# A change to a kernel

A Trainium2 kernel in Tile for eight cores. Each change is traced through the code before it is run; then its result is given, and at the end why.

## The inputs

From the reference program:

~~~python
D_MODEL = 1024
BATCH = 1
SEQ = 1024
DEPTH = 1
DEC_BATCH = 1
DEC_SEQ = 1024
PAST_LEN = 128
HEAD_DIM = 64
A_GROUPS = ((128, 1), (512, 4), (2048, 16))
A_HEADS_PER_GROUP = 4
A_HEADS = A_HEADS_PER_GROUP * len(A_GROUPS)
A_WIDTH = A_HEADS * HEAD_DIM
A_OUT = A_HEADS_PER_GROUP * HEAD_DIM
A_QBLOCK = 64
B_HEADS = 8
B_WIDTH = B_HEADS * HEAD_DIM
GRID_W = 64
NA_ROWS = 8
NA_COLS = 16
NA_QROWS = 8
NA_QCOLS = 16
ROPE_THETA = 500000.0
ROPE_DIMS = HEAD_DIM // 4
D_FF = 4 * D_MODEL
IN_COLS = 3 * A_WIDTH + 3 * B_WIDTH + 2 * D_MODEL
LN_EPS = 1e-5
DEEPNORM_ALPHA = (2.0 * DEPTH) ** 0.25
DEEPNORM_BETA = (8.0 * DEPTH) ** -0.25
NEG_INF = -1e30
kernel_name = "hybrid_dilated_neighbourhood_encoder"
_drawn_inputs = setup_float32
def setup_float32(seed: int = 0) -> dict:
    key = jax.random.key(0)
    ks = jax.random.split(key, 16)
    def nrm(k, shape, scale):
        return jax.random.normal(k, shape, jnp.float32) * scale
    return {
        'x_prompt': nrm(ks[0], (BATCH, SEQ, D_MODEL), 1.0),
        'x_sample': nrm(ks[1], (DEC_BATCH, DEC_SEQ, D_MODEL), 1.0),
        'w_in': nrm(ks[2], (DEPTH, D_MODEL, IN_COLS), D_MODEL ** -0.5),
        'b_gate': nrm(ks[3], (DEPTH, 2, D_MODEL), 0.1),
        'w_branch_a': nrm(ks[4], (DEPTH, A_OUT, D_MODEL), A_OUT ** -0.5),
        'w_branch_b': nrm(ks[5], (DEPTH, B_WIDTH, D_MODEL), B_WIDTH ** -0.5),
        'w_out': nrm(ks[6], (DEPTH, D_MODEL, D_MODEL), DEEPNORM_BETA * D_MODEL ** -0.5),
        'rel_pos_bias': nrm(ks[7], (DEPTH, B_HEADS, 2 * NA_ROWS - 1, 2 * NA_COLS - 1), 0.1),
        'ln1_g': 1.0 + nrm(ks[8], (DEPTH, D_MODEL), 0.02),
        'ln1_b': nrm(ks[9], (DEPTH, D_MODEL), 0.02),
        'w_ff1': nrm(ks[10], (DEPTH, D_MODEL, D_FF), D_MODEL ** -0.5),
        'b_ff1': nrm(ks[11], (DEPTH, D_FF), 0.02),
        'w_ff2': nrm(ks[12], (DEPTH, D_FF, D_MODEL), DEEPNORM_BETA * D_FF ** -0.5),
        'b_ff2': nrm(ks[13], (DEPTH, D_MODEL), 0.02),
        'ln2_g': 1.0 + nrm(ks[14], (DEPTH, D_MODEL), 0.02),
        'ln2_b': nrm(ks[15], (DEPTH, D_MODEL), 0.02),
    }
def setup_float32(seed=0):
    import zlib
    import numpy as np
    out = dict(_drawn_inputs(seed))
    spreads = {}
    factors = {'b_gate': 25.655,
     'rel_pos_bias': 8.0,
     'ln1_g': 7.681,
     'ln1_b': 7.326,
     'b_ff1': 19.572,
     'b_ff2': 120.487,
     'ln2_g': 24.19,
     'ln2_b': 23.892}
    for name, (base, spread) in spreads.items():
        noise = np.random.default_rng([zlib.crc32(name.encode()), seed]).standard_normal(out[name].shape)
        drawn = base * np.exp(spread * noise) if base else spread * noise
        out[name] = jnp.asarray(drawn.astype(out[name].dtype))
    for name, factor in factors.items():
        out[name] = (out[name] * factor).astype(out[name].dtype)
    return out
def setup_inputs():
    return {k: jnp.asarray(v).astype(jnp.bfloat16) for k, v in setup_float32(0).items()}
~~~

## The kernel

This version passes the check below.

~~~python
import numpy as np
import concourse.bass as bass
from concourse import mybir
from concourse.kernels.custom_comms.operand import get_peer_info
from concourse.libnrt import PhysicalAddress, logical_to_physical_core_id
BF = mybir.dt.bfloat16
F32 = mybir.dt.float32
ACT = mybir.ActivationFunctionType
ALU = mybir.AluOpType
NEG = -1e30
ALPHA = 2.0 ** 0.25
EPS = 1e-5
RG = [list(range(8))]
PW = 48
FA = 102
def input_shard_spec():
    return {}
def _np_bf16(a):
    import ml_dtypes
    return np.ascontiguousarray(np.asarray(a, dtype=np.float32).astype(ml_dtypes.bfloat16))
CCOLS = [(0, 23), (8, 31), (24, 31), (40, 24)]
CLO = [8, 0, 0, 0]
def _consts():
    half = 8
    inv = 500000.0 ** (-np.arange(half, dtype=np.float64) / half)
    ang = np.arange(1024, dtype=np.float64)[None, :] * inv[:, None]
    C = np.ones((128, 1024))
    S = np.zeros((128, 1024))
    for b in (0, 64):
        C[b:b + 8] = np.cos(ang)
        C[b + 8:b + 16] = np.cos(ang)
        S[b:b + 8] = -np.sin(ang)
        S[b + 8:b + 16] = np.sin(ang)
    rope = np.concatenate([C, S], 1)
    ident = np.eye(128)
    R = np.zeros((128, 128))
    for b in (0, 64):
        for i in range(8):
            R[b + i + 8, b + i] = 1
            R[b + i, b + i + 8] = 1
    p = np.arange(128)[:, None]
    kk = np.arange(256)[None, :]
    m0 = np.where(np.abs(kk - 64 - p) <= 64, 0, NEG)
    m1a = np.where(np.abs(kk - p) <= 64, 0, NEG)
    m1b = np.where(np.abs(kk - 128 - p) <= 64, 0, NEG)
    k1 = np.arange(128)[None, :]
    m2 = np.where((k1 % 2) == (p % 2), 0, NEG)
    small = np.concatenate([ident, R, m0, m1a, m1b, m2, ident[::-1]], 1)
    mb = []
    for Rr in range(2):
        for Cc in range(4):
            r = 8 * Rr + p // 16
            c = 16 * Cc + p % 16
            c0, n = CCOLS[Cc]
            kr = (4 * Rr + np.arange(12))[None, :, None]
            kc = (c0 + np.arange(n))[None, None, :]
            wr = np.clip(r - 4, 0, 8)[:, :, None]
            wc = np.clip(c - 8, 0, 48)[:, :, None]
            ok = (kr >= wr) & (kr < wr + 8) & (kc >= wc) & (kc < wc + 16)
            mb.append(np.where(ok, 0, NEG).reshape(128, -1))
    maskb = np.concatenate(mb, 1)
    return _np_bf16(rope), _np_bf16(small), _np_bf16(maskb)
def kernel(tc, ins, outs):
    nc = tc.nc
    rope_c, small_c, maskb_c = _consts()
    rope_d = nc.inline_tensor(rope_c, name="rope_c")
    small_d = nc.inline_tensor(small_c, name="small_c")
    maskb_d = nc.inline_tensor(maskb_c, name="maskb_c")
    TB = maskb_c.shape[1]
    pid = nc.partition_id()
    j = pid % 4
    win = ins["w_in"][0].rearrange("(k p) f -> p k f", p=128)
    stgA = nc.dram_tensor("stgA", [1024, FA], F32)
    stgB = nc.dram_tensor("stgB", [1024, 128], BF)
    rbA = nc.dram_tensor("rbA", [8, 128, FA], F32)
    rbB = nc.dram_tensor("rbB", [8, 128, 128], BF)
    vbd = nc.dram_tensor("vbd", [1024, 128], BF)
    rpbd = nc.dram_tensor("rpbd", [2, 24 * PW], BF)
    from contextlib import ExitStack
    es = ExitStack()
    with es:
        P = es.enter_context(tc.tile_pool(name="persist", bufs=1))
        PS = es.enter_context(tc.tile_pool(name="ps", bufs=1, space=bass.MemoryType.PSUM))
        def ps_mm(shape, dt=F32):
            return PS.tile(shape, dt, tag="mm", name="mm", bufs=2)
        def ps_s(shape, dt=F32):
            return PS.tile(shape, dt, tag="s", name="s", bufs=3)
        def ps_t(shape, dt=BF):
            return PS.tile(shape, dt, tag="t", name="t", bufs=2)
        def ps_v(shape, dt=F32):
            return PS.tile(shape, dt, tag="v", name="v", bufs=1)
        small = P.tile([128, 1280], BF, name="small")
        xown = P.tile([128, 2, 1024], BF, name="xown")
        vecs = P.tile([128, 64], F32, name="vecs")
        hb = P.tile([128, 16], F32, name="hb")
        x1T = P.tile([128, 8, 256], BF, name="x1T")
        halfc = P.tile([128, 1], F32, name="halfc")
        ident = small[:, 0:128]
        Rm = small[:, 128:256]
        m0 = small[:, 256:512]
        m1 = [small[:, 512:768], small[:, 768:1024]]
        m2 = small[:, 1024:1152]
        J = small[:, 1152:1280]
        M = es.enter_context(tc.tile_pool(name="mid", bufs=1))
        KB = 1024
        wout = M.tile([128, 8, 1024], BF, name="wout", offset=0)
        mergedT = M.tile([128, 8, 256], BF, name="mergedT", offset=16 * KB)
        wbr = M.tile([128, 6, 1024], BF, name="wbr", offset=20 * KB)
        attnT = M.tile([128, 6, 256], BF, name="attnT", offset=32 * KB)
        sg = M.tile([128, 8, 512], BF, name="sg", offset=35 * KB)
        E = ExitStack()
        EP = E.enter_context(tc.tile_pool(name="early", bufs=1))
        WX = E.enter_context(tc.tile_pool(name="wgx", bufs=1))
        E1 = ExitStack()
        EA = E1.enter_context(tc.tile_pool(name="early1", bufs=1, side="right"))
        xs = WX.tile([128, 8, 1024], BF, name="xs", offset=0)
        xT = EA.tile([128, 8, 1024], BF, name="xT")
        wqkv = EA.tile([128, 8, 960], BF, name="wqkv")
        rope = EA.tile([128, 2048], BF, name="rope")
        maskb = EA.tile([128, TB], BF, name="maskb")
        Eb = EA.tile([128, 2, 16 * PW], BF, name="Eb")
        Er = EA.tile([128, 2, 16 * PW], BF, name="Er")
        rp = EA.tile([2, 24, PW], BF, name="rp")
        vBn = EA.tile([128, 8, 128], BF, name="vBn")
        xoT = EP.tile([128, 8, 256], BF, name="xoT")
        Tb = EP.tile([128, 2, TB], BF, name="Tb")
        vecr = EP.tile([64, 128], BF, name="vecr")
        q01 = EP.tile([128, 1024], BF, name="q01")
        k01 = EP.tile([128, 1024], BF, name="k01")
        q2 = EP.tile([64, 1024], BF, name="q2")
        k2 = EP.tile([64, 1024], BF, name="k2")
        qB = EP.tile([128, 1024], BF, name="qB")
        kB = EP.tile([128, 1024], BF, name="kB")
        vg0 = EP.tile([128, 9, 64], BF, name="vg0")
        vg1 = EP.tile([128, 8, 64], BF, name="vg1")
        vg2 = EP.tile([128, 8, 64], BF, name="vg2")
        vB = EP.tile([128, 16, 128], BF, name="vB")
        oA = [EP.tile([128, 8, 34], F32, name=f"oA{g}") for g in range(3)]
        oB = EP.tile([128, 8, 128], BF, name="oB")
        rA = EP.tile([128, 8, FA], F32, name="rA")
        rB = EP.tile([128, 8, 128], BF, name="rB")
        def et(shape, dt, tag, bufs=2):
            return EP.tile(shape, dt, tag=tag, name=tag, bufs=bufs)
        es.enter_context(tc.manual_schedule(engines={mybir.EngineType.SP, mybir.EngineType.PE}))
        nc.vector.memset(rp[:], 0.0)
        nc.scalar.dma_start(rp[:, 4:19, 8:39], ins["rel_pos_bias"][0, bass.ds(j * 2, 2), :, :])
        nc.scalar.dma_start(rpbd[:, :], rp[:].rearrange("h a b -> h (a b)"))
        for h in range(2):
            src = bass.AP(rpbd, h * 24 * PW, [[PW, 8], [1, 16], [1, 16 * PW]])
            nc.scalar.dma_start(Er[:, h, :], src)
        if True:
            def ldx(t):
                sl = slice(t * 256, (t + 1) * 256)
                nc.sync.dma_start(xs[:, 2 * t:2 * t + 2, :], ins["x_prompt"][0, sl, :].rearrange("(a p) f -> p a f", p=128),
                                  cond=pid < 4)
                nc.gpsimd.dma_start(xs[:, 2 * t:2 * t + 2, :], ins["x_sample"][0, sl, :].rearrange("(a p) f -> p a f", p=128),
                                    cond=pid > 3)
            def ldq(a, off, n, step, w):
                for i in range(n):
                    nc.sync.dma_start(wqkv[:, :, a + i * w:a + (i + 1) * w], win[:, :, bass.ds(j * w + off + i * step, w)])
            nc.sync.dma_start(small[:, 0:256], small_d[:, 0:256])
            nc.sync.dma_start(rope[:], rope_d[:, :])
            ldx(0)
            ldx(1)
            ldq(0, 0, 2, 256, 64)
            ldq(128, 768, 2, 256, 64)
            ldx(2)
            ldx(3)
            ldq(256, 512, 2, 768, 64)
            ldq(640, 1536, 3, 256, 64)
            nc.sync.dma_start(small[:, 256:1280], small_d[:, 256:1280])
            ldq(384, 2304, 2, 512, 128)
            ldq(832, 3328, 1, 512, 128)
            nc.sync.dma_start(xown[:, 0, :], ins["x_prompt"][0, bass.ds(pid * 128, 128), :])
            nc.sync.dma_start(xown[:, 1, :], ins["x_sample"][0, bass.ds(pid * 128, 128), :])
            nc.sync.dma_start(vecr[0:16, :], ins["b_gate"][0].rearrange("g (k p) -> (g k) p", p=128))
            nc.sync.dma_start(vecr[16:24, :], ins["ln1_g"][0].rearrange("(k p) -> k p", p=128))
            nc.sync.dma_start(vecr[24:32, :], ins["ln1_b"][0].rearrange("(k p) -> k p", p=128))
            nc.sync.dma_start(vecr[32:64, :], ins["b_ff1"][0].rearrange("(k p) -> k p", p=128))
            nc.sync.dma_start(maskb[:], maskb_d[:, :])
            wg = [WX.tile([128, 2048], BF, name=f"wg{k}", offset=k * 4 * KB) for k in range(8)]
            for k in range(8):
                nc.sync.dma_start(wg[k][:], win[:, k, 3840:5888])
            nc.sync.dma_start(wbr[:, 0:2, :], ins["w_branch_a"][0].rearrange("(k p) f -> p k f", p=128))
            nc.sync.dma_start(wbr[:, 2:6, :], ins["w_branch_b"][0].rearrange("(k p) f -> p k f", p=128))
            nc.sync.dma_start(wout[:], ins["w_out"][0].rearrange("(k p) f -> p k f", p=128))
        cp = [nc.vector.tensor_copy, nc.scalar.copy]
        def xtr(t):
            pts = [ps_mm([128, 4, 128], BF), ps_t([128, 4, 128], BF)]
            for hh in range(2):
                for k in range(4):
                    kk = 4 * hh + k
                    nc.tensor.transpose(pts[hh][:, k, :], xs[:, t, kk * 128:(kk + 1) * 128], ident)
                cp[hh](xT[:, 4 * hh:4 * hh + 4, t * 128:(t + 1) * 128], pts[hh][:])
        def proj1(a, evac, hf):
            ps = ps_mm([128, 512])
            for k in range(8):
                nc.tensor.matmul(ps[:], wqkv[:, k, a:a + 128], xT[:, k, hf * 512:(hf + 1) * 512],
                                 start=(k == 0), stop=(k == 7))
                if k == 4:
                    flush()
            evac(ps, hf)
        pend = []
        def flush():
            while pend:
                pend.pop(0)[1]()
        def rope_evac(dsts):
            def f(ps, hf):
                sl = slice(hf * 512, (hf + 1) * 512)
                raw = EA.tile([128, 512], BF, tag="raw", name="raw", bufs=2)
                nc.scalar.copy(raw[:], ps[:])
                pend.append([0, lambda: rest(raw, hf, sl)])
            def rest(raw, hf, sl):
                rot = ps_s([128, 512])
                nc.tensor.matmul(rot[:], Rm, raw[:], start=True, stop=True)
                t1 = EA.tile([128, 512], BF, tag="t1", name="t1", bufs=2)
                nc.vector.tensor_mul(t1[:], raw[:], rope[:, hf * 512:(hf + 1) * 512])
                t2 = EA.tile([128, 512], BF, tag="t2", name="t2", bufs=2)
                nc.vector.tensor_mul(t2[:], rot[:], rope[:, 1024 + hf * 512:1024 + (hf + 1) * 512])
                for (p0, n, dst) in dsts:
                    nc.vector.tensor_add(dst[0:n, sl], t1[p0:p0 + n, :], t2[p0:p0 + n, :])
            return f
        def copy_evac(dst, eng):
            def f(ps, hf):
                eng(dst[:, hf * 512:(hf + 1) * 512], ps[:])
            return f
        for hf in range(2):
            for t in range(4 * hf, 4 * hf + 4):
                xtr(t)
                if t == 4:
                    flush()
            proj1(0, rope_evac([(0, 128, q01)]), hf)
            proj1(128, rope_evac([(0, 128, k01)]), hf)
        def vchunk(ps_ap, lhs, a, n):
            for k in range(8):
                nc.tensor.matmul(ps_ap, lhs(k), wqkv[:, k, a:a + n], start=(k == 0), stop=(k == 7))
        psv = ps_mm([128, 8, 64])
        for i in range(1, 8):
            o = 64 + 128 * (i - 1)
            vchunk(psv[:, i, :], lambda k: xT[:, k, o:o + 128], 640, 64)
            if i == 4:
                flush()
        nc.vector.tensor_copy(vg0[:, 1:8, :], psv[:, 1:8, :])
        psv = ps_mm([64, 2, 64])
        for i, o in ((0, 0), (1, 960)):
            vchunk(psv[:, i, :], lambda k: xT[:, k, o:o + 64], 640, 64)
        nc.vector.tensor_copy(vg0[0:64, 0:9:8, :], psv[:])
        def f_v(dst, view, a):
            psv = ps_mm([128, 8, 64])
            for i in range(8):
                for k in range(8):
                    nc.tensor.matmul(psv[:, i, :], view(i, k), wqkv[:, k, a:a + 64], start=(k == 0), stop=(k == 7))
                    if k % 4 == 3:
                        yield 140
            nc.vector.tensor_copy(dst[:], psv[:])
        def f_proj(a, evac):
            for hf in range(2):
                ps = ps_mm([128, 512])
                for k in range(8):
                    nc.tensor.matmul(ps[:], wqkv[:, k, a:a + 128], xT[:, k, hf * 512:(hf + 1) * 512],
                                     start=(k == 0), stop=(k == 7))
                    yield 263
                evac(ps, hf)
        def q_evac(ps, hf):
            for Cc in range(4):
                nc.scalar.copy(qB[:, (hf * 4 + Cc) * 128:(hf * 4 + Cc + 1) * 128].rearrange("p (r c) -> p r c", c=16),
                               ps[:].rearrange("p (r c) -> p r c", c=64)[:, :, 16 * Cc:16 * Cc + 16])
        def f_vB():
            for hf in range(2):
                psv = ps_mm([128, 4, 128])
                for t in range(4):
                    for k in range(8):
                        nc.tensor.matmul(psv[:, t, :], xT[:, k, (hf * 4 + t) * 128:(hf * 4 + t + 1) * 128],
                                         wqkv[:, k, 832:960], start=(k == 0), stop=(k == 7))
                        if k % 4 == 3:
                            yield 280
                nc.vector.tensor_copy(vBn[:, hf * 4:hf * 4 + 4, :], psv[:])
            nc.sync.dma_start(vbd[:, :].rearrange("(t p) f -> p t f", p=128), vBn[:])
            for half in range(4):
                for Cc in range(4):
                    c0, n = CCOLS[Cc]
                    nc.sync.dma_start(vB[0:4 * n, half * 4 + Cc, :],
                                      vbd[:, :].rearrange("(r c) f -> r c f", c=64)[4 * half:4 * half + 4, c0:c0 + n, :])
        offs = {}
        off = 0
        for Rr in range(2):
            for Cc in range(4):
                offs[(Rr, Cc)] = off
                off += 12 * CCOLS[Cc][1]
        def f_bias():
            for h in range(2):
                for q in range(2):
                    ps = ps_mm([128, 8 * PW])
                    nc.tensor.matmul(ps[:], J, Er[:, h, q * 8 * PW:(q + 1) * 8 * PW], start=True, stop=True)
                    nc.scalar.mul(Eb[:, h, q * 8 * PW:(q + 1) * 8 * PW], ps[:], 8.0)
                    yield 200
            for Rr in range(2):
                for Cc in range(4):
                    c0, n = CCOLS[Cc]
                    off = offs[(Rr, Cc)]
                    for h in range(2):
                        ev = Eb[:, h, :].rearrange("p (a b) -> p a b", b=PW)
                        ev = ev[:, 4 - 4 * Rr:16 - 4 * Rr, CLO[Cc]:CLO[Cc] + n]
                        nc.gpsimd.tensor_add(Tb[:, h, off:off + 12 * n].rearrange("p (a b) -> p a b", b=n), ev,
                                             maskb[:, off:off + 12 * n].rearrange("p (a b) -> p a b", b=n))
        def f_xo():
            pvv = ps_t([128, 64], BF)
            nc.tensor.transpose(pvv[:], vecr[:], ident[0:64, 0:64])
            nc.vector.tensor_copy(vecs[:], pvv[:])
            nc.vector.tensor_scalar(hb[:], vecs[:, 0:16], 0.5, None, ALU.mult)
            for s in range(2):
                pt = ps_mm([128, 8, 128], BF)
                for k in range(8):
                    nc.tensor.transpose(pt[:, k, :], xown[:, s, k * 128:(k + 1) * 128], ident)
                    if k % 4 == 3:
                        yield 280
                nc.vector.tensor_copy(xoT[:, :, s * 128:(s + 1) * 128], pt[:])
        def f_gates():
            for f in range(8):
                ps = ps_mm([128, 512])
                th = et([128, 512], BF, "thm", 2)
                for g in range(2):
                    for k in range(8):
                        nc.tensor.matmul(ps[:, g * 256:(g + 1) * 256], wg[k][:, g * 1024 + f * 128:g * 1024 + (f + 1) * 128],
                                         xoT[:, k, :], start=(k == 0), stop=(k == 7))
                        if k % 2 == 1:
                            yield 270
                for g in range(2):
                    nc.scalar.activation(th[:, g * 256:(g + 1) * 256], ps[:, g * 256:(g + 1) * 256], ACT.Tanh,
                                         bias=hb[:, g * 8 + f:g * 8 + f + 1], scale=0.5)
                nc.vector.tensor_scalar(sg[:, f, :], th[:], 0.5, 0.5, ALU.mult, ALU.add)
        fillers = [
            ("vg1", f_v(vg1, lambda i, k: xT[:, k, :].rearrange("p (s r) -> p r s", r=4)[:, i // 2, 128 * (i % 2):128 * (i % 2) + 128], 704)),
            ("qk2", f_proj(256, rope_evac([(0, 64, q2), (64, 64, k2)]))),
            ("vB", f_vB()),
            ("vg2", f_v(vg2, lambda i, k: xT[:, k, :].rearrange("p (m r) -> p r m", r=8)[:, i, :], 768)),
            ("bias", f_bias()),
            ("qB", f_proj(384, q_evac)),
            ("kB", f_proj(512, copy_evac(kB, nc.scalar.copy))),
            ("xo", f_xo()),
            ("gates", f_gates()),
        ]
        done = set()
        credit = [0.0]
        def step():
            name, gen = fillers[0]
            try:
                c = next(gen)
                for p in pend:
                    p[0] += 1
                while pend and pend[0][0] > 3:
                    pend.pop(0)[1]()
                return c
            except StopIteration:
                done.add(name)
                fillers.pop(0)
                return 0
        def fill(ns):
            credit[0] += ns
            while fillers and credit[0] > 0:
                credit[0] -= step()
        def require(*names):
            while not all(n in done for n in names):
                step()
            if names:
                flush()
        def block(q, k, mask, nk, chunks, fin, den, alt=False):
            c = {}
            def s1():
                ps = ps_s([128, nk])
                nc.tensor.matmul(ps[:], q(), k(), start=True, stop=True)
                st = ps
                negm = et([128, 1], F32, "negm", 4)[:, 0:1] if den is None else den[0]
                nc.vector.tensor_tensor_reduce(out=st[:, 0:nk], in0=ps[:], in1=mask, scale=-0.125, scalar=3e38,
                                               op0=ALU.add, op1=ALU.min, accum_out=negm)
                pb = et([128, 384], BF, "pb", 3)
                d = et([128, 1], F32, "den", 4)[:, 0:1] if den is None else den[1]
                nc.scalar.activation(pb[:, 0:nk], st[:, 0:nk], ACT.Exp, scale=-1.0, bias=negm, accum_out=d)
                c["pb"], c["d"] = pb, d
            def s2():
                pb = c["pb"]
                pt = ps_t([128, 3, 128], BF)
                ptb = et([128, 3, 128], BF, "ptb", 3)
                cpy = nc.scalar.copy if alt else nc.vector.tensor_copy
                o = 0
                for ci, (n, v) in enumerate(chunks):
                    nc.tensor.transpose(pt[0:n, ci, :], pb[:, o:o + n], ident)
                    o += n
                if all(ch[0] == chunks[0][0] for ch in chunks):
                    n = chunks[0][0]
                    cpy(ptb[0:n, 0:len(chunks), :], pt[0:n, 0:len(chunks), :])
                else:
                    for ci, (n, v) in enumerate(chunks):
                        cpy(ptb[0:n, ci, :], pt[0:n, ci, :])
                c["ptb"] = ptb
            def s3():
                pv = ps_v([128, 64])
                for ci, (n, v) in enumerate(chunks):
                    nc.tensor.matmul(pv[:], c["ptb"][0:n, ci, :], v, start=(ci == 0), stop=(ci == len(chunks) - 1))
                fin(pv, c["d"])
            return s1, s2, s3
        def finA(g, i):
            def f(pv, d):
                nc.scalar.copy(oA[g][:, i, 0:32].bitcast(BF), pv[:])
                if i == 7:
                    if g == 0:
                        nc.gpsimd.dma_start(stAv[0].rearrange("(b p) f -> p b f", p=128), oA[0][:])
                    elif g == 1:
                        for h in range(2):
                            nc.gpsimd.dma_start(stAv[1][512 * h:512 * h + 512, :].rearrange("(p r) f -> p r f", r=4),
                                                oA[1][:].rearrange("p (r h) f -> p h r f", h=2)[:, h])
                    else:
                        nc.gpsimd.dma_start(stAv[2].rearrange("(p i) f -> p i f", i=8), oA[2][:])
                        exchange_A()
            return f
        def exchange_A():
            with tc.collective(replica_groups=RG, shared_outs=[rbA[:, :, :]], sems=1) as cc:
                (recv,) = cc.sems
                inc = cc.remote_dma_broadcast_einops(rbA[:, :, :].rearrange("a b c -> (a b c)"),
                                                     stgA[:, :].rearrange("a b -> (a b)"),
                                                     remote_sem=recv, rearrange="R (S c) -> S (R c)")
                cc.wait_inc(recv, inc, acquire=[rbA[:, :, :]])
            nc.gpsimd.dma_start(rA[:], rbA[:, :, :].rearrange("r p f -> p r f"))
        def stA(g, i):
            return (oA[g][:, i, 32:33], oA[g][:, i, 33:34])
        def finB(i, h):
            def f(pv, d):
                rc = et([128, 1], F32, "rc", 4)
                nc.vector.reciprocal(rc[:], d)
                nc.vector.tensor_scalar(oB[:, i, 64 * h:64 * h + 64], pv[:], rc[:, 0:1], None, ALU.mult)
                if h == 1:
                    Rr, Cc = i // 4, i % 4
                    dst = stgB[:, :].rearrange("(r c) f -> r c f", c=64)[8 * Rr:8 * Rr + 8, 16 * Cc:16 * Cc + 16, :]
                    nc.sync.dma_start(dst, oB[:, i, :])
            return f
        stAv = [stgA[:, g * 34:(g + 1) * 34] for g in range(3)]
        q1v = q01[64:128, :].rearrange("p (s r) -> p r s", r=4)
        k1v = k01[64:128, :].rearrange("p (s r) -> p r s", r=4)
        q2v = q2[:].rearrange("p (m r) -> p r m", r=8)
        k2v = k2[:].rearrange("p (m r) -> p r m", r=8)
        qBv = qB[:].rearrange("p (b q) -> p b q", q=128)
        kBv = kB[:].rearrange("p (r c) -> p r c", c=64)
        jobs = []
        for i in range(8):
            lo, hi = max(0, 128 * i - 64), min(1024, 128 * i + 192)
            ch = [(64 if c in (0, 8) else 128, vg0[0:64 if c in (0, 8) else 128, c, :]) for c in (i, i + 1)]
            mo = lo - (128 * i - 64)
            jobs.append(((), block(lambda i=i: q01[0:64, 128 * i:128 * i + 128], lambda lo=lo, hi=hi: k01[0:64, lo:hi],
                                   m0[:, mo:mo + hi - lo], hi - lo, ch, finA(0, i), stA(0, i)), 930))
        for i in range(8):
            r, h = i // 2, i % 2
            jobs.append((("vg1",), block(lambda r=r, h=h: q1v[:, r, 128 * h:128 * h + 128], lambda r=r: k1v[:, r, :], m1[h], 256,
                                         [(128, vg1[:, 2 * r, :]), (128, vg1[:, 2 * r + 1, :])], finA(1, i), stA(1, i)), 930))
        for i in range(8):
            jobs.append((("vg2", "qk2"), block(lambda i=i: q2v[:, i, :], lambda i=i: k2v[:, i, :], m2, 128,
                                               [(128, vg2[:, i, :])], finA(2, i), stA(2, i)), 930))
        for Rr in range(2):
            for Cc in range(4):
                c0, n = CCOLS[Cc]
                i = Rr * 4 + Cc
                for h in range(2):
                    o = offs[(Rr, Cc)]
                    ch = [(4 * n, vB[0:4 * n, (Rr + a) * 4 + Cc, 64 * h:64 * h + 64]) for a in range(3)]
                    jobs.append((("vB", "qB", "kB", "bias", "xo"),
                                 block(lambda h=h, i=i: qBv[64 * h:64 * h + 64, i, :],
                                       lambda h=h, Rr=Rr, c0=c0, n=n: kBv[64 * h:64 * h + 64, 4 * Rr:4 * Rr + 12, c0:c0 + n],
                                       Tb[:, h, o:o + 12 * n], 12 * n, ch, finB(i, h), None, alt=(h == 1)), 430))
        e1_open = True
        N = len(jobs)
        for i in range(N + 3):
            w = jobs[min(i, N - 1)][2]
            if i < N:
                require(*jobs[i][0])
                if i >= 24 and e1_open:
                    e1_open = False
                    E1.close()
                    F1C = ExitStack()
                    F1 = F1C.enter_context(tc.tile_pool(name="ff1", bufs=1, side="right", reuse_waits="tile"))
                    wff1 = [F1.tile([128, 4096], BF, name=f"wff1_{k}") for k in range(8)]
                    for k in range(4):
                        nc.sync.dma_start(wff1[k][:], ins["w_ff1"][0, k * 128:(k + 1) * 128, :])
                jobs[i][1][0]()
            fill(w / 2)
            if 0 <= i - 2 < N:
                jobs[i - 2][1][1]()
            fill(w / 2)
            if 0 <= i - 3 < N:
                jobs[i - 3][1][2]()
        with tc.collective(replica_groups=RG, shared_outs=[rbB[:, :, :]], sems=1) as cc:
            (recv,) = cc.sems
            inc = cc.remote_dma_broadcast_einops(rbB[:, :, :].rearrange("a b c -> (a b c)"),
                                                 stgB[:, :].rearrange("a b -> (a b)"),
                                                 remote_sem=recv, rearrange="R (S c) -> S (R c)")
            cc.wait_inc(recv, inc, acquire=[rbB[:, :, :]])
        nc.sync.dma_start(rB[:], rbB[:, :, :].rearrange("r p f -> p r f"))
        for k in range(4, 8):
            nc.sync.dma_start(wff1[k][:], ins["w_ff1"][0, k * 128:(k + 1) * 128, :])
        require("gates")
        st = rA[:].bitcast(BF).rearrange("p r (g f) -> p r g f", f=68)
        stf = rA[:].rearrange("p r (g f) -> p r g f", f=34)
        cf = EP.tile([128, 8, 3], F32, name="cf")
        mm_ = EP.tile([128, 8], F32, name="mmx")
        nc.vector.tensor_copy(cf[:], stf[:, :, :, 32])
        nc.vector.tensor_reduce(mm_[:], cf[:], mybir.AxisListType.X, ALU.min)
        nc.vector.tensor_sub(cf[:], mm_[:].unsqueeze(2).to_broadcast([128, 8, 3]), cf[:])
        nc.scalar.activation(cf[:], cf[:], ACT.Exp)
        dn = EP.tile([128, 8, 3], F32, name="dn")
        nc.vector.tensor_mul(dn[:], cf[:], stf[:, :, :, 33])
        ds_ = EP.tile([128, 8], F32, name="ds_")
        nc.vector.tensor_reduce(ds_[:], dn[:], mybir.AxisListType.X, ALU.add)
        nc.vector.reciprocal(ds_[:], ds_[:])
        nc.vector.tensor_mul(cf[:], cf[:], ds_[:].unsqueeze(2).to_broadcast([128, 8, 3]))
        tg = [EP.tile([128, 8, 64], BF, name=f"tg{g}") for g in range(3)]
        for g in range(3):
            nc.vector.tensor_mul(tg[g][:], st[:, :, g, 0:64], cf[:, :, g].unsqueeze(2).to_broadcast([128, 8, 64]))
        nc.vector.tensor_add(tg[0][:], tg[0][:], tg[1][:])
        nc.vector.tensor_add(tg[0][:], tg[0][:], tg[2][:])
        for s in range(2):
            pt = ps_t([128, 2, 128], BF)
            for k in range(2):
                nc.tensor.transpose(pt[:, k, :], tg[0][:, 4 * s + 2 * k:4 * s + 2 * k + 2, :].rearrange("p a b -> p (a b)"), ident)
            nc.vector.tensor_copy(attnT[:, 0:2, s * 128:(s + 1) * 128], pt[:])
        for s in range(2):
            pt = ps_t([128, 4, 128], BF)
            for k in range(4):
                nc.tensor.transpose(pt[:, k, :], rB[:, 4 * s + k, :], ident)
            nc.vector.tensor_copy(attnT[:, 2:6, s * 128:(s + 1) * 128], pt[:])
        def branch(s, f):
            ps = (ps_mm if f % 2 else ps_s)([128, 256])
            fs = slice(f * 128, (f + 1) * 128)
            ts = slice(s * 128, (s + 1) * 128)
            for k in range(2):
                nc.tensor.matmul(ps[:, 0:128], wbr[:, k, fs], attnT[:, k, ts], start=(k == 0), stop=(k == 1))
            for k in range(2, 6):
                nc.tensor.matmul(ps[:, 128:256], wbr[:, k, fs], attnT[:, k, ts], start=(k == 2), stop=(k == 5))
            tm = P.tile([128, 256], BF, tag="tmb", name="tmb", bufs=2)
            nc.vector.tensor_mul(tm[:].rearrange("p (g t) -> p g t", g=2), ps[:].rearrange("p (g t) -> p g t", g=2),
                                 sg[:, f, :].rearrange("p (g s t) -> p s g t", g=2, s=2)[:, s])
            nc.vector.tensor_add(mergedT[:, f, ts], tm[:, 0:128], tm[:, 128:256])
        for f in range(8):
            branch(0, f)
        for f in range(4):
            branch(1, f)
        E.close()
        L = es.enter_context(tc.tile_pool(name="late", bufs=1, reuse_waits="tile"))
        wff2 = [L.tile([128, 4, 1024], BF, name=f"wff2_{k}") for k in range(8)]
        gb = L.tile([128, 5, 1024], BF, name="gb")
        z = [L.tile([128, 1024], F32, name=f"z{s}") for s in range(2)]
        xh = [L.tile([128, 1024], BF, name=f"xh{s}") for s in range(2)]
        def lt(shape, dt, tag, bufs=2):
            return L.tile(shape, dt, tag=tag, name=tag, bufs=bufs)
        for q in range(8):
            nc.sync.dma_start(wff2[q][:], ins["w_ff2"][0, q * 512:(q + 1) * 512, :].rearrange("(k p) f -> p k f", p=128))
        for i, nm in enumerate(["ln1_g", "ln1_b", "b_ff2", "ln2_g", "ln2_b"]):
            nc.sync.dma_start(gb[:, i, :], ins[nm][0:1, :].to_broadcast([128, 1024]))
        nc.gpsimd.memset(halfc[:], -0.5)
        nc.vector.scalar_tensor_tensor(gb[:, 1, :], gb[:, 1, :], ALPHA, gb[:, 2, :], ALU.mult, ALU.add)
        def ln_stats(zt):
            stt = lt([128, 2, 6], F32, "stt")
            for h in range(2):
                nc.vector.bn_stats(stt[:, h, :], zt[:, h * 512:(h + 1) * 512])
            mv = lt([128, 2], F32, "mv")
            nc.vector.bn_aggr(mv[:], stt[:].rearrange("p a b -> p (a b)"))
            rs = lt([128, 1], F32, "rs")
            nc.vector.tensor_scalar(rs[:], mv[:, 1:2], EPS, None, ALU.add)
            nc.gpsimd.tensor_tensor(rs[:], rs[:], halfc[:], ALU.pow)
            return mv, rs
        def wo(s):
            for h in range(2):
                ps = ps_mm([128, 512])
                hs = slice(h * 512, (h + 1) * 512)
                for k in range(8):
                    nc.tensor.matmul(ps[:], mergedT[:, k, s * 128:(s + 1) * 128], wout[:, k, hs], start=(k == 0), stop=(k == 7))
                nc.vector.scalar_tensor_tensor(z[s][:, hs], xown[:, s, hs], ALPHA, ps[:], ALU.mult, ALU.add)
            mv, rs = ln_stats(z[s])
            nc.vector.tensor_scalar(xh[s][:], z[s][:], mv[:, 0:1], rs[:, 0:1], ALU.subtract, ALU.mult)
        def x1t(s):
            pts = [ps_t([128, 4, 128], BF) for _ in range(2)]
            for k in range(8):
                nc.tensor.transpose(pts[k % 2][:, k // 2, :], xh[s][:, k * 128:(k + 1) * 128], ident)
            for k in range(8):
                pk = pts[k % 2][:, k // 2, :]
                if k % 2:
                    nc.scalar.activation(x1T[:, k, s * 128:(s + 1) * 128], pk, ACT.Identity, bias=vecs[:, 24 + k:25 + k], scale=vecs[:, 16 + k:17 + k])
                else:
                    nc.vector.tensor_scalar(x1T[:, k, s * 128:(s + 1) * 128], pk, vecs[:, 16 + k:17 + k], vecs[:, 24 + k:25 + k], ALU.mult, ALU.add)
        def ff1(f, t0, n):
            ps = ps_mm([128, 256]) if n == 256 else ps_s([128, 128])
            for k in range(8):
                nc.tensor.matmul(ps[:], wff1[k][:, f * 128:(f + 1) * 128], x1T[:, k, t0:t0 + n], start=(k == 0), stop=(k == 7))
            rl = lt([128, 256], BF, "rl", 3)
            nc.scalar.activation(rl[:, 0:n], ps[:], ACT.Relu, bias=vecs[:, 32 + f:33 + f])
            nc.vector.tensor_mul(hidT[:, f, t0:t0 + n], rl[:, 0:n], rl[:, 0:n])
        wo(0)
        for f in range(4, 8):
            branch(1, f)
        wo(1)
        hidT = M.tile([128, 32, 256], BF, name="hidT", offset=20 * KB)
        xr = [M.tile([128, 1024], F32, name=f"xr{s}", offset=(36 + 4 * s) * KB) for s in range(2)]
        NF = 9
        x1t(0)
        for f in range(NF):
            ff1(f, 0, 128)
        x1t(1)
        for f in range(NF):
            ff1(f, 128, 128)
        for f in range(NF, 32):
            ff1(f, 0, 256)
        for s in range(2):
            nc.gpsimd.tensor_mul(xr[s][:], xh[s][:], gb[:, 0, :])
            nc.vector.scalar_tensor_tensor(xr[s][:], xr[s][:], ALPHA, gb[:, 1, :], ALU.mult, ALU.add)
        F1C.close()
        GP = es.enter_context(tc.tile_pool(name="gat", bufs=1, side="right", reuse_waits="tile"))
        gat = [GP.tile([128, 8, 1024], BF, name=f"gat{s}") for s in range(2)]
        with tc.collective(replica_groups=RG, shared_outs=[gat[0][:], gat[1][:]], sems=2) as cc:
            for s in range(2):
                for h in range(2):
                    ps = ps_mm([128, 512])
                    hs = slice(h * 512, (h + 1) * 512)
                    for f in range(32):
                        nc.tensor.matmul(ps[:], hidT[:, f, s * 128:(s + 1) * 128], wff2[f // 4][:, f % 4, hs], start=(f == 0), stop=(f == 31))
                    nc.vector.tensor_add(z[s][:, hs], ps[:], xr[s][:, hs])
                mv, rs = ln_stats(z[s])
                nc.vector.tensor_scalar(xh[s][:], z[s][:], mv[:, 0:1], rs[:, 0:1], ALU.subtract, ALU.mult)
                nc.vector.tensor_mul(xh[s][:], xh[s][:], gb[:, 3, :])
                nc.vector.tensor_add(xh[s][:], xh[s][:], gb[:, 4, :])
                recv = cc.sems[s]
                for arm in tc.SwitchCoreId([mybir.EngineType.Pool], n=128):
                    rank = arm.logical % 8
                    base = arm.logical - rank
                    phys = [PhysicalAddress.from_phys(logical_to_physical_core_id(base + r, 0)) for r in range(8)]
                    peer = [get_peer_info(phys[r], phys[0]) for r in range(8)]
                    if rank == 0:
                        if s == 0:
                            cc.wait_entry_barrier(synchronizes=[])
                        cc.wait_inc(recv, sum(bin(peer[r].peer_dma_mask).count("1") for r in range(1, 8)), acquire=[gat[s][:]])
                    else:
                        cc.remote_dma(gat[s][:, rank, :], xh[s][:], remote_sem=recv, pid=peer[rank].peer_pid,
                                      routing_id=peer[rank].peer_routing_id, dma_engine_mask=peer[rank].peer_dma_mask)
                nc.sync.dma_start(outs[s][0, 0:128, :], xh[s][:], cond=pid < 1)
                nc.sync.dma_start(outs[s][0, 128:1024, :].rearrange("(r p) f -> p r f", p=128), gat[s][:, 1:8, :], cond=pid < 1)
~~~

## The check

Each version is built for the chip and then run in the instruction-level simulator with its race detector on. The run must end, and the outputs must be finite and agree with the reference within bounds. A version can fail by a data race, a semaphore race, a deadlock, NaN or inf, wrong values, a read of memory that it has not written, or a refusal by the build. The simulator fills memory that was never written with NaN and refuses most reads of bytes that still belong to an earlier tile. Tile gives a tile its slot at its first write; tiles of one tag take their slots in the order in which the code first writes them, while other ready work may be reordered; a deadlock over slots is found when the kernel is built. The race detector takes semaphore waits and drains, with what follows from them, as order. Queue order serves between TensorE's matmuls and transposes, except in the row-tile case below; on another engine it does not order a compute instruction's write after an earlier compute instruction's read, whatever the distance. It also counts as data races, when nothing orders them, two engines on one PSUM bank and 32-partition quadrant, reads included; two matmuls from different row tiles of one tiling mode into one bank and quadrant; and two Pool instructions in which different Q7 cores both read or both write the same 16 partitions, the cores being counted from each operand's start partition. A wait on an engine's compute instruction covers its earlier compute instructions. Most reads of SBUF or PSUM bytes last written under another tensor's name are refused, padding included.

## Change 1, to the kernel above

~~~diff
--- before.py
+++ after.py
@@ -143,18 +143,19 @@
             return EP.tile(shape, dt, tag=tag, name=tag, bufs=bufs)
         es.enter_context(tc.manual_schedule(engines={mybir.EngineType.SP, mybir.EngineType.PE}))
         nc.vector.memset(rp[:], 0.0)
-        nc.scalar.dma_start(rp[:, 4:19, 8:39], ins["rel_pos_bias"][0, bass.ds(j * 2, 2), :, :])
-        nc.scalar.dma_start(rpbd[:, :], rp[:].rearrange("h a b -> h (a b)"))
+        nc.gpsimd.dma_start(rp[:, 4:19, 8:39], ins["rel_pos_bias"][0, bass.ds(j * 2, 2), :, :])
+        nc.gpsimd.dma_start(rpbd[:, :], rp[:].rearrange("h a b -> h (a b)"))
         for h in range(2):
             src = bass.AP(rpbd, h * 24 * PW, [[PW, 8], [1, 16], [1, 16 * PW]])
-            nc.scalar.dma_start(Er[:, h, :], src)
+            nc.gpsimd.dma_start(Er[:, h, :], src)
         if True:
             def ldx(t):
                 sl = slice(t * 256, (t + 1) * 256)
-                nc.sync.dma_start(xs[:, 2 * t:2 * t + 2, :], ins["x_prompt"][0, sl, :].rearrange("(a p) f -> p a f", p=128),
+                dp = nc.sync.dma_start(xs[:, 2 * t:2 * t + 2, :], ins["x_prompt"][0, sl, :].rearrange("(a p) f -> p a f", p=128),
                                   cond=pid < 4)
-                nc.gpsimd.dma_start(xs[:, 2 * t:2 * t + 2, :], ins["x_sample"][0, sl, :].rearrange("(a p) f -> p a f", p=128),
+                ds = nc.scalar.dma_start(xs[:, 2 * t:2 * t + 2, :], ins["x_sample"][0, sl, :].rearrange("(a p) f -> p a f", p=128),
                                     cond=pid > 3)
+                tc.declare_no_dep(ds.ins, dp.ins, reason="each core runs one of the two loads")
             def ldq(a, off, n, step, w):
                 for i in range(n):
                     nc.sync.dma_start(wqkv[:, :, a + i * w:a + (i + 1) * w], win[:, :, bass.ds(j * w + off + i * step, w)])
~~~

### Trace

1. Hunks in order.
 - The two `rp`/`rpbd` DMAs and the two `Er` DMAs move from `nc.scalar` to `nc.gpsimd`. They touch SBUF `rp` [2,24,48], DRAM `rpbd` [2,1152] and SBUF `Er` [128,2,768].
 - In `ldx(t)` the `x_prompt` load stays on `nc.sync` and is named `dp`.
 - The `x_sample` load moves from `nc.gpsimd` to `nc.scalar` and is named `ds`. Both write `xs[:, 2t:2t+2, :]`.
 - `tc.declare_no_dep(ds.ins, dp.ins, ...)` is added. No shape, tag, pool or PSUM use changes.

2. Is the `rp` chain legal on the Pool queue? The first DMA goes from DRAM to `rp[:, 4:19, 8:39]`, with 2x15 runs of 31 bf16. Nothing casts, transposes or touches PSUM. The source uses `bass.ds(j * 2, 2)`, with j from `pid % 4`, so rows 0, 2, 4 or 6 for two rows out of 8: in bounds. Pool evaluated an expression of `pid` before (`cond=pid > 3`). SWDGE serves plain and irregular copies, so this is legal.

3. Does the chain stay ordered? `nc.vector.memset(rp[:], 0.0)` precedes the load (WAW), the load precedes the store to `rpbd` (RAW), and the store precedes the `Er` reads (RAW in DRAM). The Trainium skill's DMA page says two DMAs on one queue are not ordered and that the completion semaphore is needed. Here every operand is still a tracked tile or the `rpbd` handle, and no exemption names these instructions, so Tile supplies those waits. They were needed on the scalar queue too, and the move removes none.

4. Bounds of the hand-built `src`: for h=1 the last index is 1152 + 7*48 + 15 + 767 = 2270, below 2304. For h=0 it is 1118. The store writes all 2304 elements of `rpbd`, border zeros included from the memset. No unwritten byte is read. The destination `Er[:, h, :]` has 128 partitions of 768 elements, matching 8*16*768.

5. `f_bias` reads `Er[:, h, ...]` on PE. Could PE pass before the Pool DMA lands? The RAW edge follows the tile, not the engine, so PE waits on the new DMA. Nothing in this chain depends on PE, so no cycle forms.

6. Is `ds` legal on ACT? It is a 128-partition bf16 copy from DRAM to SBUF; HWDGE runs on SP or ACT. Descriptors are about 256 runs of 2 KiB over 16 engines, far below 65,535. `cond=pid > 3` is the same kind of conditional DMA as SP's `cond=pid < 4`.

7. Are the two conditions exclusive and exhaustive? Core 0: `dp` runs, `ds` does not. Core 3: the same. Core 4: `ds` runs alone. Core 7: the same. So removing their WAW edge leaves no pair of writes on any core. For t=0, 1, 2 and 3 the slices 0:2, 2:4, 4:6 and 6:8 are distinct between calls, so there is no other overlap.

8. Does the reader still wait on both? In `xtr(0)`, PE reads `xs[:, 0, ...]`. Formerly `ds` waited for `dp`, so a wait on `ds` alone also covered `dp`. With that edge gone, on core 0 PE needs its own wait on `dp`. The exemption names only the pair (ds, dp); the edges from each writer to the transpose are not named. The hazard would be an access history that drops `dp` as overwritten by `ds`. The printed lines do not show how that history treats an exempt pair. The page on Tile describes RAW tracking and waits per processor; it does not claim that one writer's wait covers another. Nothing printed removes the `dp` RAW edge, so this remains the residual risk.

9. The `wg[k]` tiles reuse the `xs` bytes: `offset=k * 4 * KB` spans 0 to 32 KiB, over 16 KiB of `xs`. The release of `xs` depends on all accessors, so both loads and the transposes are covered. Even through the transposes alone, the loads have landed by then if step 8 holds.

10. Deadlock or semaphore trouble? The four `ds` loads on ACT wait for no compute: `xs` is the first tile at its offset. ACT copies in `xtr` follow PE, which follows `ds`; the scalar queue carries `ds` earlier in the code and with no later need. A skipped load must still let its waiter through; the SP load already relies on this on cores 4 to 7. Pool's later `f_bias` adds read `Eb`, downstream of the `Er` DMAs on the same queue, in a consistent direction.

11. Weighing: the conditions are complementary, values and bounds are unchanged, and the chain keeps its tracked edges. The riskiest access is PE's read of `xs` after `dp` on cores 0 to 3. It is closed as far as shown by the exemption naming only `ds.ins, dp.ins`, which leaves the transpose's own RAW edges. The forecast is a pass; if that edge is lost, a data race would appear first.

Verdict before the run: it passes the check (chance of passing: 77 in 100).

### Result

The version failed with a data race.

~~~text
concourse.bass_interp.WorkerRaceCondition: Worker process crashed during simulation: 1 (exit code 1), 2 (exit code 1), 4 (exit code 1)
Worker 1 raised bass_rust.RaceCondition: Single-core race (core 0)
WRITE(xs_130) without proper synchronization with prior op READ(xs_130) which is PE instruction #1, but this WRITE is only synchronized with PE instructions through #0. The current op is SDMA packets on HWDGE queue of SP (qSPDynamicHW) engines 0,1,2,3,4,5,6,7,8,9,10,11,12,13,14,15 (#2 on engine 0).
Prior Instruction I-3489 :  PE Ldweights wait:S[DMAHW0_88]>=16 in=[dt.bfloat16@xs_130_set:[[8192, 128], [1, 128]]] is_transpose=True tile_size=(128, 128) tile_position=(0, 0)  layer=timed_kernel
Current Instruction I-167 :  SP DMACopy out=[dt.bfloat16@xs_130_set:[[8192, 128], [1024, 2], [1, 1024]], R64[SP_bcreg0_lo:SP_bcreg0_hi]] in=[dt.bfloat16@x_prompt_set:R[SP_tmp_5296][[1024, 128], [131072, 2], [1, 1024]], R64[SP_bcreg0_lo:SP_bcreg0_hi]] queue=qSPDynamicHW mode=Copy oob_is_err=False cce_op=AluOpType.bypass single_packet=False ant_dge_precooked=True  update:S[DMAHW4_88]+=16 layer=timed_kernel
Prior Instruction Traceback:
File "kernel.py", line 230, in kernel
xtr(t)
File "kernel.py", line 194, in xtr
nc.tensor.transpose(pts[hh][:, k, :], xs[:, t, kk * 128:(kk + 1) * 128], ident)
Current Instruction Traceback:
File "kernel.py", line 164, in kernel
ldx(0)
File "kernel.py", line 154, in ldx
dp = nc.sync.dma_start(xs[:, 2 * t:2 * t + 2, :], ins["x_prompt"][0, sl, :].rearrange("(a p) f -> p a f", p=128),
~~~

## Trying a fix

Step 8 named this hazard. I-3489, the `xtr` Ldweights, waits on DMAHW0_88; `dp`, I-167, raises DMAHW4_88, so its `xs` write is unordered with that read. `tc.declare_no_dep` cut the likely only path, `dp` to `ds` to transpose. Restoring that edge covers every `ldx` call and reader.

~~~diff
--- before.py
+++ after.py
@@ -156,5 +156,4 @@
                 ds = nc.scalar.dma_start(xs[:, 2 * t:2 * t + 2, :], ins["x_sample"][0, sl, :].rearrange("(a p) f -> p a f", p=128),
                                     cond=pid > 3)
-                tc.declare_no_dep(ds.ins, dp.ins, reason="each core runs one of the two loads")
             def ldq(a, off, n, step, w):
                 for i in range(n):
~~~

Without the exemption, `ds` on the scalar queue waits for `dp`'s completion, and the transpose's wait on `ds` then covers both, as it did when `ds` was on Pool. `dp` depends on nothing that ACT produces, so the new wait closes no cycle. The moved `rp` chain keeps its tracked edges. What remains is a fault in that chain or in the conditional ACT load that the first race hid, which seems unlikely. Chance of passing: 91 in 100.

The patched version passed the check.

The run shows that the edge between the two loads is enough to order the transposes, and that the swapped queues pass with it. It does not show that this edge is the only remedy: an edge of the transposes' own to `dp` would meet the rule as well. The patched version was not run on a chip. The patch cures the fault. It gives up the independence of the two loads: each `ds` waits again for its `dp`, as in the kernel before the change, though each core runs only one of them. The moves of the `rp` chain and of `ds` stay, neither tested alone.

## Why change 1 failed

The rule that decides the case: a reader must be ordered after every load that may have written its bytes, and complementary conditions excuse only the pair of writes. In the kernel before the change, the `x_sample` load came second and was ordered after the `x_prompt` load, so a transpose that waited for the later load also followed the earlier one. The message and the passing run together bear this out.

A chip could be harmed on cores 0 to 3 (not run): the Trainium skill's DMA page says data has landed only once the full semaphore count has arrived, so PE could transpose stale `xs`.

The trace in hindsight. Step 8 found the right place and the right mechanism, saying that PE "needs its own wait on `dp`", then closed it with "Nothing printed removes the `dp` RAW edge". It took the transpose to hold a separate edge to each writer, while noting that the printed lines do not show how the history treats an exempt pair. The two writes cover the identical slice, so the history likely kept `ds` alone as the last writer. The patched version, which differs only in the exemption, passed. Step 7's complementary conditions excuse the write-write pair but say nothing of a reader that must follow whichever load runs.

The fallback in step 9 rests on its own "if step 8 holds" and lapses with step 8: if PE does not follow `dp`, the transposes do not show that `dp` has landed. The failing run does not test its release argument over all accessors.

Step 4's arithmetic holds: 2270 for h=1, 1118 for h=0, below 2304. Step 11 did name a data race as the fallback, on the right access, but its ground for a pass, that the exemption "leaves the transpose's own RAW edges", repeats the error of step 8.

To carry over. When a dependency between two writes of the same bytes is declared away, check that every later access to those bytes is still ordered after the earlier write, by its own wait or through another path, because the removed edge may have been the only path between them.
